# A change to a kernel

A Trainium2 kernel in raw Bass. Each change is traced through the code before it is run; then its result is given, and at the end why.

## The inputs

From the reference program:

~~~python
D_MODEL = 1024
BATCH = 1
SEQ = 1024
DEPTH = 1
DEC_BATCH = 1
DEC_SEQ = 1024
PAST_LEN = 128
MIX_WIDTH = D_MODEL
ATTN_WIDTH = MIX_WIDTH // 2
POOL_WIDTH = MIX_WIDTH - ATTN_WIDTH
HEAD_DIM = 64
N_HEADS = ATTN_WIDTH // HEAD_DIM
N_KV_HEADS = 2
GQA_GROUP = N_HEADS // N_KV_HEADS
KV_WIDTH = N_KV_HEADS * HEAD_DIM
ROT_PAIRS = HEAD_DIM // 4
ROPE_THETA = 10000.0
GRID_W = 64
Q_BLOCK = 128
POOL_WINDOWS = (2, 4, 8, 16)
N_POOL_GROUPS = len(POOL_WINDOWS)
POOL_GROUP_W = POOL_WIDTH // N_POOL_GROUPS
IN_WIDTH = ATTN_WIDTH + 2 * KV_WIDTH + POOL_WIDTH
N_EXPERTS = 16
CAPACITY_FACTOR = 2
D_FF = 2048
LN_EPS = 1e-5
RMS_EPS = 1e-6
ALPHA = (2.0 * DEPTH) ** 0.25
BETA = (8.0 * DEPTH) ** -0.25
kernel_name = "hybrid_attn_pool_ec_moe_encoder"
_drawn_inputs = setup_inputs
def setup_inputs(seed: int = 0) -> dict:
    key = jax.random.key(seed)
    ks = jax.random.split(key, 20)
    f32 = jnp.float32
    nrm = lambda k, shape, s: jax.random.normal(k, shape, f32) * s
    return {
        "x_prompt": jax.random.normal(ks[0], (BATCH, SEQ, D_MODEL), f32),
        "x_sample": jax.random.normal(ks[1], (DEC_BATCH, DEC_SEQ, D_MODEL), f32),
        "ln_in_g": 1.0 + nrm(ks[2], (D_MODEL,), 0.02),
        "ln_in_b": nrm(ks[3], (D_MODEL,), 0.02),
        "w_in": nrm(ks[4], (DEPTH, D_MODEL, IN_WIDTH), D_MODEL ** -0.5),
        "q_norm_g": 1.0 + nrm(ks[5], (DEPTH, HEAD_DIM), 0.02),
        "k_norm_g": 1.0 + nrm(ks[6], (DEPTH, HEAD_DIM), 0.02),
        "w_pool": nrm(ks[7], (DEPTH, N_POOL_GROUPS, POOL_GROUP_W, POOL_GROUP_W), POOL_GROUP_W ** -0.5),
        "pool_scale": 1.0 + nrm(ks[8], (DEPTH, POOL_WIDTH), 0.02),
        "w_out": nrm(ks[9], (DEPTH, MIX_WIDTH, D_MODEL), BETA * MIX_WIDTH ** -0.5),
        "ln1_g": 1.0 + nrm(ks[10], (DEPTH, D_MODEL), 0.02),
        "ln1_b": nrm(ks[11], (DEPTH, D_MODEL), 0.02),
        "w_router": nrm(ks[12], (DEPTH, D_MODEL, N_EXPERTS), D_MODEL ** -0.5),
        "w_gate": nrm(ks[13], (DEPTH, N_EXPERTS, D_MODEL, D_FF), D_MODEL ** -0.5),
        "w_up": nrm(ks[14], (DEPTH, N_EXPERTS, D_MODEL, D_FF), D_MODEL ** -0.5),
        "w_down": nrm(ks[15], (DEPTH, N_EXPERTS, D_FF, D_MODEL), BETA * D_FF ** -0.5),
        "ln2_g": 1.0 + nrm(ks[16], (DEPTH, D_MODEL), 0.02),
        "ln2_b": nrm(ks[17], (DEPTH, D_MODEL), 0.02),
    }
def setup_inputs(seed=0):
    import zlib
    import numpy as np
    out = dict(_drawn_inputs(seed))
    spreads = {}
    factors = {'ln_in_b': 2.867,
     'q_norm_g': 8.0,
     'k_norm_g': 8.0,
     'pool_scale': 7.677,
     'ln1_g': 2.688,
     'ln1_b': 2.755,
     'ln2_g': 2.855,
     'ln2_b': 2.874}
    for name, (base, spread) in spreads.items():
        noise = np.random.default_rng([zlib.crc32(name.encode()), seed]).standard_normal(out[name].shape)
        drawn = base * np.exp(spread * noise) if base else spread * noise
        out[name] = __import__('jax').numpy.asarray(drawn.astype(out[name].dtype))
    for name, factor in factors.items():
        out[name] = (out[name] * factor).astype(out[name].dtype)
    return out
~~~

## The kernel

This version passes the check below. Parts that the changes do not touch are left out, as marked.

~~~python
import numpy as np
from contextlib import ExitStack
import concourse.bass as bass
from concourse import mybir
def encoder_layer(nc, x, ln_in_g, ln_in_b, w_in, qk_gain, w_pool, pool_scale, w_out, ln1_g, ln1_b, w_router,
                  w_gate, w_up, w_down, ln2_g, ln2_b, rope_cos, rope_sin, pool_edge, eye, out):
    f32, f32r, u32 = mybir.dt.float32, mybir.dt.float32r, mybir.dt.uint32
    ALU, ACT, AX = mybir.AluOpType, mybir.ActivationFunctionType, mybir.AxisListType
    P = 128
    TOK, D = x.shape
    GROUPS = 2
    SEQ = TOK // GROUPS
    KD = D // P
    HD = 64
    HEADS, KVH = 8, 2
# ... lines 16 to 20 left out
    PAD = max(WINDOWS) // 2
    NW = len(WINDOWS)
    E, _, F = w_gate.shape
    KF = F // P
    CAP = 2 * SEQ // E
    LN_EPS, RMS_EPS, ALPHA = 1e-5, 1e-6, 2.0 ** 0.25
    TILES = TOK // P
    GT = SEQ // P
    def dram(name, shape, dt=f32):
        return nc.dram_tensor(name, shape, dt, kind="Internal").ap()
# ... lines 31 to 37 stand in the diff
    ctx = ExitStack()
    with ctx:
        def sem(name):
            return ctx.enter_context(nc.semaphore(name))
        def alloc(stack):
# ... lines 43 to 52 stand in the diff
            body(0, True, False)
            with eng.Fori(1, n - 1) as i:
                body(i, False, False)
            body(n - 1, False, True)
        sb = alloc(ctx)
# ... lines 58 to 67 left out
        sb, pb = alloc(sa), palloc(sa)
        PAIRS = TILES // 2
# ... lines 70 to 83 left out
        qkv = sb("qkv", [P, 2, KVH, KVC])
# ... lines 85 to 93 left out
        sb = alloc(keep)
        SLOTS = KVH * GROUPS
        QH = HEADS // KVH
        QC = QH * HD
        PAIR_H = QH // 2
        mix_at = sb("mix_at", [P, KVH, PAIR_H, TOK])
        mix_pl = sb("mix_pl", [P, NW, TOK])
        sB = ExitStack()
        sb, pb = alloc(sB), palloc(sB)
# ... lines 103 to 113 stand in the diff
        prob = sb("prob", [P, 2, SEQ])
        pt_h = sb("pt_h", [P, 2, GT, QB], f32r)
        pt_l = sb("pt_l", [P, 2, GT, QB], f32r)
        o_hl = sb("o_hl", [P, 2, QB])
        at_tok = sb("at_tok", [P, GT, 2 * HD])
        nmax = sb("nmax", [P, 2])
        rsum = sb("rsum", [P, 2 * GT])
        rinv = sb("rinv", [P, 2 * GT])
        ident_r = sb("ident_r", [P, P], f32r)
# ... lines 123 to 129 left out
        ps_s = [pb(f"ps_s{i}", [P, SEQ]) for i in range(2)]
        ps_t = [pb(f"ps_t{i}", [P, 4, P]) for i in range(2)]
        ps_pv = pb("ps_pv", [P, 512])
        ps_m = pb("ps_m", [P, 4, P])
        sB.close()
        sc = ExitStack()
        sb, pb = alloc(sc), palloc(sc)
# ... lines 137 to 163 left out
        sb, pb = alloc(se), palloc(se)
# ... lines 165 to 180 left out
        GOFF = 32
# ... lines 182 to 205 left out
        scat = [sem(f"scat{g}") for g in range(GROUPS)]
        sf = ExitStack()
        sb = alloc(sf)
        FR = 4
# ... lines 210 to 222 left out
        def used(e, c):
            if c < NUP:
                return gu_done, KF * e + 2 * (c // 2) + 2
# ... lines 226 to 233 stand in the diff
        m_full, m_free = sem("m_full"), sem("m_free")
        u_in, m_ready, pm_done, pl_ready = sem("u_in"), sem("m_ready"), sem("pm_done"), sem("pl_ready")
        pool_self = sem("pool_self")
# ... lines 237 to 263 stand in the diff
        win_hi, win_lo = sem("win_hi"), sem("win_lo")
        var_ready, sd_ready, xln_ready = sem("var_ready"), sem("sd_ready"), sem("xln_ready")
        xln_st = [sem(f"xln_st{i}") for i in range(2)]
        xt_done, xt_hi, xt_lo = sem("xt_done"), sem("xt_hi"), sem("xt_lo")
        q_done, kv_done, u_done = sem("q_done"), sem("kv_done"), sem("u_done")
        ss_ready, rms_sd = sem("ss_ready"), sem("rms_sd")
# ... lines 270 to 276 stand in the diff
        block = ctx.enter_context(nc.Block())
        @block.sync
        def _(sp):
            sp.dma_start(xin[:, 0, :], x[0:P, :]).then_inc(x_in[0], 16)
            sp.dma_start(xin[:, 1, :], x[P:2 * P, :]).then_inc(x_in[1], 16)
            for dst, src in ((ident[:, :], eye), (gain_b[:, 0, :], ln_in_g), (gain_b[:, 1, :], ln_in_b),
# ... lines 283 to 285 left out
                sp.dma_start(dst, src).then_inc(const_in, 16)
            for k in range(KD):
                if k >= RAW:
# ... lines 289 to 295 stand in the diff
                    rows = [bass.ds(at(sp, j * (2 * P) + k * P), P) for k in range(4)] if not (last_b and hf == 1) else \
                        [bass.ds(j * (2 * P) + k * P, P) for k in range(2)]
                    for tt in range(2):
                        sp.wait_ge(xln_ready, 2 * j + tt + 1)
                        sp.dma_start(xln_d[rows[tt], :], xln[:, tt, :]).then_inc(xln_st[tt], 16)
                        if not (last_b and hf == 1):
                            sp.dma_start(xin[:, tt, :], x[rows[2 + tt], :]).then_inc(x_in[tt], 16)
                    for tt in range(2):
                        sp.wait_ge(v_ready, 2 * j + tt + 1)
# ... lines 305 to 317 stand in the diff
                             (edge_t[:, :, :, :], pool_edge.rearrange("p (w s n) -> p w s n", w=NW, s=2)),
# ... lines 319 to 333 stand in the diff
                sp.dma_start(dst, src).then_inc(c_const, 16)
            for k in range(KM):
# ... lines 336 to 340 left out
            def stage_c(b, first, last_b):
                rows = [bass.ds(at(sp, (2 * b + k) * P), P) for k in range(2 if last_b else 4)]
                for sl in range(2):
                    i = 2 * b + sl
                    if not last_b:
                        sp.wait_ge(r_ready, 2 * i + 2)
                        sp.dma_start(res[:, sl, :], xln_d[rows[2 + sl], :]).then_inc(res_in[sl], 16)
                    sp.wait_ge(h_ready, i + 1)
                    sp.dma_start(h_d[rows[sl], :], hid[:, sl, :]).then_inc(h_st[sl], 16)
                    sp.wait_ge(acc_ready, i + 1)
                    sp.dma_start(acc_d[rows[sl], :], acc[:, sl, :]).then_inc(acc_st[sl], 16)
# ... lines 352 to 388 left out
        def _(pe):
            def stage_a(b, first, last_b):
                for hf in range(2):
# ... lines 392 to 404 left out
                    for tt in range(2):
# ... lines 406 to 408 left out
                        for ps, c0, c1, done in ((ps_q, 0, AW, q_done), (ps_kv, AW, QKVW, kv_done)):
# ... lines 410 to 412 left out
                            for k in range(KD):
# ... lines 414 to 417 left out
                                for n, (a, w) in enumerate(((xt_h, win_h), (xt_h, win_l), (xt_l, win_h))):
                                    last = nc.tensor.matmul(ps[:, 0:c1 - c0], a[:, hf, k, t], w[:, k, c0:c1],
                                                            start=k == 0 and n == 0, stop=k == KD - 1 and n == 2)
                            last.then_inc(done, 1)
                    for cp in range(2):
                        if not start:
                            pe.wait_ge(u_ready, 2 * j - 1 + cp)
                        for c in range(2):
                            c0 = QKVW + (2 * cp + c) * P
                            for k in range(KD):
                                for n, (w, a) in enumerate(((win_h, xt_h), (win_h, xt_l), (win_l, xt_h))):
                                    last = nc.tensor.matmul(ps_u[cp][:, c, :], w[:, k, c0:c0 + P], a[:, hf, k, :],
                                                            start=k == 0 and n == 0, stop=k == KD - 1 and n == 2)
                        last.then_inc(u_done, 1)
            steps(pe, PAIRS // 2, stage_a)
# ... lines 433 to 468 stand in the diff
                        if not (first and t == 0):
                            pe.wait_ge(pt_lo, 2 * (NSTEP * s + t) + r - 1)
                        for c in range(4):
                            k = 4 * r + c
                            last = nc.tensor.transpose(ps_t[r][:, c, :], prob[:, t % 2, k * P:(k + 1) * P], ident[:, :])
                        last.then_inc(t_done, 1)
# ... lines 475 to 481 stand in the diff
                        for n, pt in enumerate((pt_h, pt_l)):
                            last = nc.tensor.matmul(ps_pv[:, 0:QB], v_hl[:, k, :], pt[:, b % 2, k, :],
                                                    start=k == 0 and n == 0, stop=k == GT - 1 and n == 1)
                    last.then_inc(pv_done, 1)
                def add_halves(b):
                    pe.wait_ge(o_ready, NQB * s + b + 1)
                    m_turn(("add", b))
                    for c in range(2):
                        last = nc.tensor.matmul(ps_m[:, c, 0:HD], o_hl[:, b % 2, c * P:(c + 1) * P], ident2[:, :],
                                                start=True, stop=True)
                    last.then_inc(m_full, 1)
                def back(b):
                    m_turn(("back", b))
                    for c in range(2):
# ... lines 496 to 520 stand in the diff
                if n >= 2:
                    pe.wait_ge(pl_ready, n - 1)
                for c in range(SEQ // 512):
                    last = nc.tensor.matmul(ps_s[n % 2][:, c * 512:(c + 1) * 512], wp_sb[:, w, :],
                                            mix_pl[:, w, g * SEQ + c * 512:g * SEQ + (c + 1) * 512], start=True, stop=True)
                last.then_inc(pm_done, 1)
            stage_end(pe, 2)
            pe.wait_ge(c_const, 48)
            def out_proj(i, sl, c, start, first_tile):
# ... lines 530 to 533 left out
                for k in range(KM):
                    if first_tile and c == 0:
                        pe.wait_ge(wo_lo, k + 1)
                    cols = slice(c * 512, (c + 1) * 512)
                    for n, (a, w) in enumerate(((mx_h, wo_h), (mx_h, wo_l), (mx_l, wo_h))):
                        last = nc.tensor.matmul(ps_o[sl][:, cols], a[:, sl, k, :], w[:, k, cols],
                                                start=k == 0 and n == 0, stop=k == KM - 1 and n == 2)
                last.then_inc(o_done, 1)
# ... lines 542 to 635 left out
        def _(act):
            act.wait_ge(eps_set, 1)
            def ln_in_sd(j):
                for tt in range(2):
                    act.wait_ge(var_ready, 2 * j + tt + 1)
                    nc.scalar.activation(sd[:, tt, :], mv[:, tt, 1:2], ACT.Sqrt, bias=eps[:, 0:1]).then_inc(sd_ready, 1)
            def stage_a(b, first, last_b):
                for hf in range(2):
                    j = 2 * b + hf
                    start = first and hf == 0
                    for tt in range(2):
# ... lines 647 to 650 left out
                        nc.scalar.activation(xt_h[:, hf, :, tt * P:(tt + 1) * P], ps_xt[tt][:, :, :], ACT.Copy).then_inc(xt_hi, 1)
                    for tt in range(2):
# ... lines 653 to 655 left out
                            act.wait_ge(ss_ready, i)
                        nc.scalar.activation(sq[:, 0:AW], ps_q[:, :], ACT.Square)
# ... lines 658 to 664 stand in the diff
                        nc.scalar.activation(rn[:, tt, 0:HEADS + KVH], ss[:, tt, 0:HEADS + KVH], ACT.Sqrt,
                                             bias=eps[:, 1:2], scale=1.0 / HD).then_inc(rms_sd, 1)
                    if not (last_b and hf == 1):
                        ln_in_sd(j + 1)
                    row = at(act, j * (2 * P))
                    for cp in range(2):
# ... lines 671 to 673 left out
                        nc.scalar.activation(ust[:, hf, 2 * cp:2 * cp + 2, :], ps_u[cp][:, :, :], ACT.Copy).then_inc(u_ready, 1)
                    act.wait_ge(u_ready, 2 * j + 2)
                    act.dma_start(ut_d[:, :, bass.ds(row, 2 * P)].rearrange("w p t -> p w t"),
                                  ust[:, hf, :, :]).then_inc(u_st[hf], 16)
            ln_in_sd(0)
            for k in range(KD):
                act.wait_ge(win_in[k % RAW], 16 * (k // RAW + 1))
                nc.scalar.activation(win_h[:, k, :], win_raw[:, k % RAW, :], ACT.Copy).then_inc(win_hi, 1)
# ... lines 682 to 712 stand in the diff
                        act.wait_ge(t_done, 2 * (NSTEP * s + t) + r + 1)
                        if t % 2 == 0 and r == 0 and not (first and b < 2):
# ... lines 715 to 750 stand in the diff
                act.wait_ge(b_const, 80)
                nc.scalar.activation(mix_pl[:, w, g * SEQ:(g + 1) * SEQ], ps_s[n % 2][:, :], ACT.Identity,
                                     scale=psc[:, w:w + 1]).then_inc(pl_ready, 1)
            stage_end(act, 2)
            def mix_hi(i, sl, start):
                if not start:
                    act.wait_ge(o_done, 2 * i - 2)
                cols = bass.ds(at(act, i * P), P)
                nc.scalar.activation(mx_h[:, sl, 0:NW, :], mix_at.rearrange("p v j t -> p (v j) t")[:, :, cols], ACT.Copy)
                nc.scalar.activation(mx_h[:, sl, NW:KM, :], mix_pl[:, :, cols], ACT.Copy).then_inc(mx_hi, 1)
            mix_hi(0, 0, True)
            for k in range(KM):
                act.wait_ge(wo_in[k % 2], 16 * (k // 2 + 1))
                nc.scalar.activation(wo_h[:, k, :], wo_raw[:, k % 2, :], ACT.Copy).then_inc(wo_hi, 1)
            def logit_copy(i):
                act.wait_ge(l_done, i + 1)
                nc.scalar.activation(logits[:, bass.ds(i, 1), :], ps_l[:, 0:E].unsqueeze(1), ACT.Copy).then_inc(l_ready, 1)
            def ht_copy(i, start):
# ... lines 769 to 771 left out
                nc.scalar.activation(ht[:, :, :], ps_ht[:, :, :], ACT.Copy).then_inc(ht_ready, 1)
# ... lines 773 to 835 left out
        def _(dve):
# ... lines 837 to 863 left out
            def stage_a(b, first, last_b):
                for hf in range(2):
                    j = 2 * b + hf
                    start = first and hf == 0
                    for tt in range(2):
                        i = 2 * j + tt
                        dve.wait_ge(xt_hi, i + 1)
                        nc.vector.tensor_tensor(xt_l[:, hf, :, tt * P:(tt + 1) * P], ps_xt[tt][:, :, :],
                                                xt_h[:, hf, :, tt * P:(tt + 1) * P].bitcast(f32), ALU.subtract).then_inc(xt_lo, 1)
                    for tt in range(2):
# ... lines 874 to 876 left out
                        nc.vector.reduce_sum(ss[:, tt, 0:H], sq[:, :].rearrange("p (h c) -> p h c", c=HD), axis=AX.X).then_inc(ss_ready, 1)
# ... lines 878 to 885 left out
                        nc.vector.tensor_tensor(qn[:, tt, AW:QKW].rearrange("p (h c) -> p h c", c=HD),
                                                ps_kv[:, 0:KVW].rearrange("p (h c) -> p h c", c=HD),
                                                rn[:, tt, HEADS:H].unsqueeze(2).to_broadcast([P, KVH, HD]),
# ... lines 889 to 893 left out
            ln_in_apply(0, True)
            for k in range(KD):
# ... lines 896 to 913 stand in the diff
                        dve.wait_ge(pt_hi, 2 * (NSTEP * s + t) + r + 1)
# ... lines 915 to 938 stand in the diff
                dve.wait_ge(mx_hi, i + 1)
                nc.vector.tensor_tensor(mx_l[:, sl, 0:NW, :], mix_at.rearrange("p v j t -> p (v j) t")[:, :, cols],
                                        mx_h[:, sl, 0:NW, :].bitcast(f32), ALU.subtract)
                nc.vector.tensor_tensor(mx_l[:, sl, NW:KM, :], mix_pl[:, :, cols],
                                        mx_h[:, sl, NW:KM, :].bitcast(f32), ALU.subtract).then_inc(mx_lo, 1)
            mix_lo(0, 0)
            for k in range(KM):
                dve.wait_ge(wo_hi, k + 1)
                nc.vector.tensor_tensor(wo_l[:, k, :], wo_raw[:, k % 2, :], wo_h[:, k, :].bitcast(f32),
                                        ALU.subtract).then_inc(wo_lo, 1)
# ... lines 949 to 1065 left out
        def _(pool):
            pool.wait_ge(const_in, 96)
            def stage_a(b, first, last_b):
                for hf in range(2):
                    j = 2 * b + hf
                    start = first and hf == 0
                    for tt in range(2):
# ... lines 1073 to 1080 left out
                        for s in range(2):
                            sn = sin_t[:, bass.ds(i, 1), :].rearrange("p t (a s c) -> p t a s c", s=2, c=16)[:, :, :, s, :]
# ... lines 1083 to 1085 left out
                        cs = cos_t[:, bass.ds(i, 1), :]
                        nc.gpsimd.tensor_tensor(qn3, qn3, cs.to_broadcast([P, H, HD]), ALU.mult)
# ... lines 1088 to 1094 stand in the diff
                                                           rot[:, c0:c1].rearrange("p (v c) -> p v c", v=KVH), ALU.add)
                        last.then_inc(roped, 1)
            steps(pool, PAIRS // 2, stage_a)
            stage_end(pool, 1)
            nc.gpsimd.memset(upad[:, 0:PAD], 0.0)
            nc.gpsimd.memset(upad[:, PAD + SEQ:], 0.0)
            def split_q(n):
                s, h = divmod(n, QH)
# ... lines 1103 to 1109 stand in the diff
                nc.gpsimd.tensor_tensor(q_hl[:, n % 2, :, HD:P], q, q_hl[:, n % 2, :, 0:HD].bitcast(f32),
                                        ALU.subtract).then_inc(q_split, 1)
            def pool_window(n):
                g, w = divmod(n, NW)
                if n:
                    pool.wait_ge(m_ready, n)
                pool.dma_start(upad[:, PAD:PAD + SEQ], ut_d[w, :, g * SEQ:(g + 1) * SEQ]).then_inc(u_in, 16)
                pool.wait_ge(u_in, 16 * n + 16)
                src, n_in, width = upad, SEQ + 2 * PAD, 1
                for k in range(w + 1):
# ... lines 1120 to 1123 left out
                    src, width = dst, 2 * width
# ... lines 1125 to 1191 left out
    rows = lambda v: np.ascontiguousarray(np.broadcast_to(v, (128, v.shape[-1])))
# ... lines 1193 to 1195 left out
    col = np.tile(np.arange(grid_w), seq // grid_w).astype(np.float32)[:, None] * inv.astype(np.float32)
# ... lines 1197 to 1229 left out
~~~

## The check

Each version is built for the chip and then run in the instruction-level simulator with its race detector on. The run must end, and the outputs must be finite and agree with the reference within bounds. A version can fail by a data race, a semaphore race, a deadlock, NaN or inf, wrong values, a read of memory that it has not written, or a refusal by the build. The simulator fills memory that was never written with NaN and refuses most reads of bytes that still belong to an earlier tile. The race detector takes semaphore waits and drains, with what follows from them, as order. Queue order serves between TensorE's matmuls and transposes, except in the row-tile case below; on another engine it does not order a compute instruction's write after an earlier compute instruction's read, whatever the distance. It also counts as data races, when nothing orders them, two engines on one PSUM bank and 32-partition quadrant, reads included; two matmuls from different row tiles of one tiling mode into one bank and quadrant; and two Pool instructions in which different Q7 cores both read or both write the same 16 partitions, the cores being counted from each operand's start partition. A wait on an engine's compute instruction covers its earlier compute instructions. Most reads of SBUF or PSUM bytes last written under another tensor's name are refused, padding included.

## Change 1, to the kernel above

~~~diff
--- before.py
+++ after.py
@@ -31,7 +31,8 @@
     xln_d = dram("xln_d", (TOK, D))
     KVC = AW // KVH + 2 * HD
     q_d = dram("q_d", (KVH * TOK, AW // KVH))
-    kv_d = dram("kv_d", (KVH * TOK, 2 * HD))
+    k_d = dram("k_d", (KVH * TOK, HD))
+    v_d = dram("v_d", (KVH * TOK, HD))
     ut_d = dram("ut_d", (NW, P, TOK))
     h_d = dram("h_d", (TOK, D))
     acc_d = dram("acc_d", (TOK, D))
@@ -43,10 +44,6 @@
             return lambda name, shape, dt=f32: stack.enter_context(nc.sbuf_tensor(name, shape, dt))
         def palloc(stack):
             return lambda name, shape, dt=f32: stack.enter_context(nc.psum_tensor(name, shape, dt))
-        def some_steps(eng, n, body):
-            body(0, True)
-            with eng.Fori(1, n) as i:
-                body(i, False)
         def at(eng, value):
             return value if isinstance(value, int) else eng.snap(value)
         def steps(eng, n, body):
@@ -103,11 +100,12 @@
         QB = 2 * P
         NQB = QH * SEQ // QB
         q_raw = sb("q_raw", [P, GT, QC])
-        kv_raw = sb("kv_raw", [P, GT, 2 * HD])
+        k_raw = sb("k_raw", [P, GT, HD])
+        v_raw = sb("v_raw", [P, GT, HD])
         kd_h = sb("kd_h", [P, GT, P], f32r)
         kd_l = sb("kd_l", [P, GT, P], f32r)
-        kt_h = sb("kt_h", [P, SEQ], f32r)
-        kt_l = sb("kt_l", [P, SEQ], f32r)
+        kt_h = sb("kt_h", [P, 2 * SEQ], f32r)
+        kt_l = sb("kt_l", [P, 2 * SEQ], f32r)
         v_hl = sb("v_hl", [P, GT, P], f32r)
         q_hl = sb("q_hl", [P, 2, GT, P], f32r)
         qt_hl = sb("qt_hl", [P, 2, SEQ], f32r)
@@ -226,8 +224,8 @@
             return dn_done, (KF // 2) * e + (c - NUP) + 1
         stage_over = sem("stage_over")
         ident_ready = sem("ident_ready")
-        b_const, q_in, kv_in = sem("b_const"), sem("q_in"), sem("kv_in")
-        k_hi, kv_split = sem("k_hi"), sem("kv_split")
+        b_const, q_in, k_in, v_in = sem("b_const"), sem("q_in"), sem("k_in"), sem("v_in")
+        k_hi, k_split, v_hi, v_split = sem("k_hi"), sem("k_split"), sem("v_hi"), sem("v_split")
         q_split = sem("q_split")
         s_done, max_ready, exp_ready, t_done = sem("s_done"), sem("max_ready"), sem("exp_ready"), sem("t_done")
         pt_hi, pt_lo, pv_done, o_ready = sem("pt_hi"), sem("pt_lo"), sem("pv_done"), sem("o_ready")
@@ -237,27 +235,41 @@
         def stage_end(eng, n):
             eng.drain().then_inc(stage_over, 1)
             eng.wait_ge(stage_over, 5 * n)
-        turns = [("K", 0, r) for r in range(GT // 4)] + [("K", 1, r) for r in range(GT // 4)]
-        turns += [("Q", 0, r) for r in range(GT // 4)]
         NSTEP = QH * GT
+        k_turn_at = {6: (0, 0), 8: (0, 1), 22: (1, 0), 24: (1, 1)}
         q_turn_at = {3: 0, 5: 1}
-        def after_step(t):
-            pv = t // 2 - 1 if t % 2 == 0 and 2 <= t <= NSTEP else None
-            add = (t - 3) // 2 if t % 2 == 1 and 3 <= t <= NSTEP + 1 else None
-            back = (t - 4) // 2 if t % 2 == 0 and 4 <= t <= NSTEP + 2 else None
+        def before_step(t, last):
+            found = []
+            if t in k_turn_at and not last:
+                found.append(("K", *k_turn_at[t]))
+            if t < NSTEP and t % GT in q_turn_at and not (last and t // GT + 1 == QH):
+                found.append(("Q", (t // GT + 1) % QH, q_turn_at[t % GT]))
+            return found
+        def after_step(t, start):
+            pv = t // 2 - 1 if t % 2 == 0 else None
+            add = (t - 3) // 2 if t % 2 == 1 else None
+            back = (t - 4) // 2 if t % 2 == 0 and t >= 2 else None
             if back is not None and (back // (NQB // QH)) % 2 == 0:
                 back = None
-            return pv, add, back
-        for t in range(NSTEP + 3):
-            pv, add, back = after_step(t)
-            if t < NSTEP and t % GT in q_turn_at and t // GT + 1 < QH:
-                turns.append(("Q", t // GT + 1, q_turn_at[t % GT]))
-            if add is not None:
-                turns.append(("add", add))
-            if back is not None:
-                turns.append(("back", back))
-        turn = {what: n for n, what in enumerate(turns)}
-        TURNS = len(turns)
+            return tuple(None if b is not None and b < 0 and start else b for b in (pv, add, back))
+        def turns_of(last):
+            found = []
+            for t in range(NSTEP + (3 if last else 0)):
+                found += before_step(t, last)
+                _, add, back = after_step(t, False)
+                found += [("add", add)] if add is not None else []
+                found += [("back", back)] if back is not None else []
+            return {what: n for n, what in enumerate(found)}
+        turn_mid, turn_last = turns_of(False), turns_of(True)
+        TURNS = len(turn_mid)
+        first_turns = [("K", 0, 0), ("K", 0, 1), ("K", 1, 0), ("K", 1, 1), ("Q", 0, 0), ("Q", 0, 1)]
+        TURN0 = len(first_turns) - 2
+        def turn_no(s, last, what):
+            return TURNS * s + TURN0 + (turn_last if last else turn_mid)[what]
+        def q_turn(s, first, last, h):
+            if h == 0:
+                return len(first_turns) - 1 if first else turn_no(s - 1, False, ("Q", 0, 1))
+            return turn_no(s, last, ("Q", h, 1))
         const_in = sem("const_in")
         x_in = [sem(f"x_in{i}") for i in range(2)]
         win_in = [sem(f"win_in{i}") for i in range(RAW)]
@@ -270,7 +282,8 @@
         qn_ready, v_ready, roped = sem("qn_ready"), sem("v_ready"), sem("roped")
         u_ready = sem("u_ready")
         q_st = [sem(f"q_st{i}") for i in range(2)]
-        kv_st = [sem(f"kv_st{i}") for i in range(2)]
+        k_st = [sem(f"k_st{i}") for i in range(2)]
+        v_st = [sem(f"v_st{i}") for i in range(2)]
         u_st = [sem(f"u_st{i}") for i in range(2)]
         eps_set = sem("eps_set")
         stage_a_read = sem("stage_a_read")
@@ -289,7 +302,8 @@
                     sp.wait_ge(win_lo, k - RAW + 1)
                 sp.dma_start(win_raw[:, k % RAW, :], w_in[k * P:(k + 1) * P, :]).then_inc(win_in[k % RAW], 16)
             q_t = q_d.rearrange("(v t) c -> v t c", v=KVH)
-            kv_t = kv_d.rearrange("(v t) c -> v t c", v=KVH)
+            k_t = k_d.rearrange("(v t) c -> v t c", v=KVH)
+            v_t = v_d.rearrange("(v t) c -> v t c", v=KVH)
             def stage_a(b, first, last_b):
                 for hf in range(2):
                     j = 2 * b + hf
@@ -305,13 +319,16 @@
                         sp.wait_ge(roped, 2 * j + tt + 1)
                         sp.dma_start(q_t[:, rows[tt], :].rearrange("v p c -> p v c"),
                                      qkv[:, tt, :, 0:KVC - 2 * HD]).then_inc(q_st[tt], 16)
-                        sp.dma_start(kv_t[:, rows[tt], :].rearrange("v p c -> p v c"),
-                                     qkv[:, tt, :, KVC - 2 * HD:KVC]).then_inc(kv_st[tt], 16)
+                        sp.dma_start(k_t[:, rows[tt], :].rearrange("v p c -> p v c"),
+                                     qkv[:, tt, :, KVC - 2 * HD:KVC - HD]).then_inc(k_st[tt], 16)
+                        sp.dma_start(v_t[:, rows[tt], :].rearrange("v p c -> p v c"),
+                                     qkv[:, tt, :, KVC - HD:KVC]).then_inc(v_st[tt], 16)
             steps(sp, PAIRS // 2, stage_a)
             for tt in range(2):
                 sp.wait_ge(xln_st[tt], 16 * PAIRS)
                 sp.wait_ge(q_st[tt], 16 * PAIRS)
-                sp.wait_ge(kv_st[tt], 16 * PAIRS)
+                sp.wait_ge(k_st[tt], 16 * PAIRS)
+                sp.wait_ge(v_st[tt], 16 * PAIRS)
                 sp.wait_ge(u_st[tt], 8 * PAIRS)
             stage_end(sp, 1)
             for dst, src in ((ident2[0:HD, :], eye[0:HD, 0:HD]), (ident2[HD:P, :], eye[0:HD, 0:HD]),
@@ -319,15 +336,30 @@
                              (wp_sb[:, :, :], w_pool.rearrange("w c d -> c w d")),
                              (psc[:, :], pool_scale)):
                 sp.dma_start(dst, src).then_inc(b_const, 16)
-            def stage_b(s, first):
+            def load_k(s, first):
                 rows = bass.ds(at(sp, s * SEQ), SEQ)
                 if not first:
-                    sp.wait_ge(kv_split, 4 * s)
-                sp.dma_start(kv_raw[:, :, :], kv_d[rows, :].rearrange("(t p) c -> p t c", p=P)).then_inc(kv_in, 16)
+                    sp.wait_ge(k_split, 2 * s)
+                sp.dma_start(k_raw[:, :, :], k_d[rows, :].rearrange("(t p) c -> p t c", p=P)).then_inc(k_in, 16)
+            def load_v(s, first):
+                rows = bass.ds(at(sp, s * SEQ), SEQ)
+                if not first:
+                    sp.wait_ge(v_split, s)
+                sp.dma_start(v_raw[:, :, :], v_d[rows, :].rearrange("(t p) c -> p t c", p=P)).then_inc(v_in, 16)
+            def load_q(s, first):
+                rows = bass.ds(at(sp, s * SEQ), SEQ)
                 if not first:
                     sp.wait_ge(q_split, QH * s)
                 sp.dma_start(q_raw[:, :, :], q_d[rows, :].rearrange("(t p) c -> p t c", p=P)).then_inc(q_in, 16)
-            some_steps(sp, SLOTS, stage_b)
+            load_k(0, True)
+            load_q(0, True)
+            load_v(0, True)
+            def stage_b(s, first, last_s):
+                if not last_s:
+                    load_k(s + 1, False)
+                    load_v(s + 1, False)
+                    load_q(s + 1, False)
+            steps(sp, SLOTS, stage_b)
             stage_end(sp, 2)
             for dst, src in ((wr_sb[:, :, :], w_router.rearrange("(k p) e -> p k e", p=P)),
                              (gain_b[:, 0, :], ln1_g), (gain_b[:, 1, :], ln1_b)):
@@ -433,36 +465,42 @@
             stage_end(pe, 1)
             pe.wait_ge(b_const, 80)
             pe.wait_ge(ident_ready, 1)
-            def stage_b(s, first):
+            def through_m(number, what, s):
+                if what[0] == "K":
+                    _, lo, r = what
+                    src = (kd_h, kd_l)[lo]
+                    pe.wait_ge(k_split, 2 * s + 2)
+                else:
+                    _, h, r = what
+                    src = q_hl[:, h % 2, :, :]
+                    pe.wait_ge(q_split, QH * s + h + 1)
+                if not isinstance(number, int) or number > 0:
+                    pe.wait_ge(m_free, number)
+                for c in range(4):
+                    last = nc.tensor.transpose(ps_m[:, c, :].bitcast(f32r), src[:, 4 * r + c, :], ident_r[:, :])
+                last.then_inc(m_full, 1)
+            def scores(s, t, kt_at, early, q_number):
+                h = t // GT
+                if t % GT == 0:
+                    pe.wait_ge(m_free, q_number + 1)
+                if not early:
+                    pe.wait_ge(exp_ready, NSTEP * s + t - 1)
+                q = qt_hl[:, h % 2, (t % GT) * P:(t % GT + 1) * P]
+                for c in range(SEQ // 512):
+                    k = bass.ds(kt_at + c * 512, 512)
+                    cols = slice(c * 512, (c + 1) * 512)
+                    nc.tensor.matmul(ps_s[t % 2][:, cols], q, kt_h[:, k], start=True, stop=False)
+                    last = nc.tensor.matmul(ps_s[t % 2][:, cols], q, kt_l[:, k], start=False, stop=True)
+                last.then_inc(s_done, 1)
+            for n, what in enumerate(first_turns):
+                through_m(n, what, 0)
+            scores(0, 0, 0, True, q_turn(0, True, False, 0))
+            scores(0, 1, 0, True, None)
+            def stage_b(s, first, last_s):
+                here = (s % 2) * SEQ
+                there = SEQ - here
                 def m_turn(what):
-                    n = turn[what]
-                    if not (first and n == 0):
-                        pe.wait_ge(m_free, TURNS * s + n)
-                pe.wait_ge(kv_split, 4 * s + 2)
-                for lo, kd in enumerate((kd_h, kd_l)):
-                    for r in range(GT // 4):
-                        m_turn(("K", lo, r))
-                        for c in range(4):
-                            last = nc.tensor.transpose(ps_m[:, c, :].bitcast(f32r), kd[:, 4 * r + c, :], ident_r[:, :])
-                        last.then_inc(m_full, 1)
-                def q_transposes(h, r):
-                    pe.wait_ge(q_split, QH * s + h + 1)
-                    m_turn(("Q", h, r))
-                    for c in range(4):
-                        last = nc.tensor.transpose(ps_m[:, c, :].bitcast(f32r), q_hl[:, h % 2, 4 * r + c, :], ident_r[:, :])
-                    last.then_inc(m_full, 1)
-                def scores(t):
-                    h = t // GT
-                    if t % GT == 0:
-                        pe.wait_ge(m_free, TURNS * s + turn[("Q", h, 1)] + 1)
-                    if not (first and t < 2):
-                        pe.wait_ge(exp_ready, NSTEP * s + t - 1)
-                    q = qt_hl[:, h % 2, (t % GT) * P:(t % GT + 1) * P]
-                    for c in range(SEQ // 512):
-                        cols = slice(c * 512, (c + 1) * 512)
-                        nc.tensor.matmul(ps_s[t % 2][:, cols], q, kt_h[:, cols], start=True, stop=False)
-                        last = nc.tensor.matmul(ps_s[t % 2][:, cols], q, kt_l[:, cols], start=False, stop=True)
-                    last.then_inc(s_done, 1)
+                    pe.wait_ge(m_free, turn_no(s, last_s, what))
                 def transposes(t):
                     pe.wait_ge(exp_ready, NSTEP * s + t + 1)
                     for r in range(2):
@@ -475,7 +513,7 @@
                 def values(b):
                     pe.wait_ge(pt_lo, 2 * (NSTEP * s + 2 * b + 2))
                     if b == 0:
-                        pe.wait_ge(kv_split, 4 * s + 4)
+                        pe.wait_ge(v_split, s + 1)
                     if not (first and b == 0):
                         pe.wait_ge(o_ready, NQB * s + b)
                     for k in range(GT):
@@ -496,25 +534,24 @@
                         i = (2 * b + c) % GT
                         last = nc.tensor.transpose(ps_m[:, c, :], at_tok[:, i, :], ident[:, :])
                     last.then_inc(m_full, 1)
-                for r in range(2):
-                    q_transposes(0, r)
-                scores(0)
-                scores(1)
-                for t in range(NSTEP + 3):
+                for t in range(NSTEP + (3 if last_s else 0)):
                     if t < NSTEP:
                         if t + 2 < NSTEP:
-                            scores(t + 2)
+                            scores(s, t + 2, here, False, q_turn(s, first, last_s, (t + 2) // GT))
+                        elif not last_s:
+                            scores(s + 1, t + 2 - NSTEP, there, False, q_turn(s + 1, False, None, 0))
+                        for what in before_step(t, last_s):
+                            ahead = what[0] == "K" or what[1] == 0
+                            through_m(turn_no(s, last_s, what), what, s + 1 if ahead else s)
                         transposes(t)
-                        if t % GT in q_turn_at and t // GT + 1 < QH:
-                            q_transposes(t // GT + 1, q_turn_at[t % GT])
-                    pv, add, bk = after_step(t)
+                    pv, add, bk = after_step(t, first)
                     if pv is not None:
                         values(pv)
                     if add is not None:
                         add_halves(add)
                     if bk is not None:
                         back(bk)
-            some_steps(pe, SLOTS, stage_b)
+            steps(pe, SLOTS, stage_b)
             for n in range(GROUPS * NW):
                 g, w = divmod(n, NW)
                 pe.wait_ge(m_ready, n + 1)
@@ -658,7 +695,7 @@
                         act.wait_ge(kv_done, i + 1)
                         nc.scalar.activation(sq[:, AW:QKW], ps_kv[:, 0:KVW], ACT.Square)
                         if not start:
-                            act.wait_ge(kv_st[tt], 16 * j)
+                            act.wait_ge(v_st[tt], 16 * j)
                         nc.scalar.activation(qkv[:, tt, :, KVC - HD:KVC],
                                              ps_kv[:, KVW:2 * KVW].rearrange("p (v c) -> p v c", c=HD), ACT.Copy).then_inc(v_ready, 1)
                         act.wait_ge(ss_ready, i + 1)
@@ -682,31 +719,40 @@
             steps(act, PAIRS // 2, stage_a)
             stage_end(act, 1)
             nc.scalar.activation(ident_r[:, :], ident[:, :], ACT.Copy).then_inc(ident_ready, 1)
-            def stage_b(s, first):
-                act.wait_ge(kv_in, 16 * s + 16)
+            def k_hi_copy(s):
+                act.wait_ge(k_in, 16 * s + 16)
+                for d in range(2):
+                    last = nc.scalar.activation(kd_h[:, :, d * HD:(d + 1) * HD], k_raw[:, :, :], ACT.Copy)
+                last.then_inc(k_hi, 1)
+            def v_hi_copy(s, first):
+                act.wait_ge(v_in, 16 * s + 16)
                 if not first:
                     act.wait_ge(pv_done, NQB * s)
-                for d in range(2):
-                    last = nc.scalar.activation(kd_h[:, :, d * HD:(d + 1) * HD], kv_raw[:, :, 0:HD], ACT.Copy)
-                last.then_inc(k_hi, 1)
-                nc.scalar.activation(v_hl[:, :, 0:HD], kv_raw[:, :, HD:2 * HD], ACT.Copy).then_inc(k_hi, 1)
-                def full(what):
-                    act.wait_ge(m_full, TURNS * s + turn[what] + 1)
-                for lo, kt in enumerate((kt_h, kt_l)):
-                    for r in range(2):
-                        full(("K", lo, r))
-                        nc.scalar.activation(kt[:, r * 512:(r + 1) * 512], ps_m[:, :, :].bitcast(f32), ACT.Copy).then_inc(m_free, 1)
-                def q_copy(h, r):
-                    full(("Q", h, r))
-                    nc.scalar.activation(qt_hl[:, h % 2, r * 512:(r + 1) * 512], ps_m[:, :, :].bitcast(f32), ACT.Copy,
-                                         scale=HD ** -0.5).then_inc(m_free, 1)
-                def exp(t):
-                    act.wait_ge(max_ready, NSTEP * s + t + 1)
-                    if not (first and t < 2):
-                        act.wait_ge(t_done, 2 * (NSTEP * s + t - 1))
-                    i = t % (2 * GT)
-                    nc.scalar.activation(prob[:, t % 2, :], ps_s[t % 2][:, :], ACT.Exp, bias=nmax[:, t % 2:t % 2 + 1],
-                                         accum_out=rsum[:, i:i + 1]).then_inc(exp_ready, 1)
+                nc.scalar.activation(v_hl[:, :, 0:HD], v_raw[:, :, :], ACT.Copy).then_inc(v_hi, 1)
+            def from_m(number, what, kt_at):
+                act.wait_ge(m_full, number + 1)
+                src = ps_m[:, :, :].rearrange("p c t -> p (c t)")
+                if what[0] == "K":
+                    _, lo, r = what
+                    nc.scalar.activation((kt_h, kt_l)[lo][:, bass.ds(kt_at + r * 512, 512)], src, ACT.Copy).then_inc(m_free, 1)
+                else:
+                    _, h, r = what
+                    last = nc.scalar.activation(qt_hl[:, h % 2, r * 512:(r + 1) * 512], src, ACT.Copy, scale=HD ** -0.5)
+                    last.then_inc(m_free, 1)
+            def exp(s, t, early):
+                act.wait_ge(max_ready, NSTEP * s + t + 1)
+                if not early:
+                    act.wait_ge(t_done, 2 * (NSTEP * s + t - 1))
+                i = t % (2 * GT)
+                nc.scalar.activation(prob[:, t % 2, :], ps_s[t % 2][:, :], ACT.Exp, bias=nmax[:, t % 2:t % 2 + 1],
+                                     accum_out=rsum[:, i:i + 1]).then_inc(exp_ready, 1)
+            k_hi_copy(0)
+            for n, what in enumerate(first_turns):
+                from_m(n, what, 0)
+            v_hi_copy(0, True)
+            exp(0, 0, True)
+            exp(0, 1, True)
+            def stage_b(s, first, last_s):
                 def hi(t):
                     b = t // 2
                     for r in range(2):
@@ -715,36 +761,34 @@
                             act.wait_ge(pv_done, NQB * s + b - 1)
                         nc.scalar.activation(pt_h[:, b % 2, 4 * r:4 * r + 4, (t % 2) * P:(t % 2 + 1) * P],
                                              ps_t[r][:, :, :], ACT.Copy).then_inc(pt_hi, 1)
-                for r in range(2):
-                    q_copy(0, r)
-                exp(0)
-                exp(1)
-                if not first:
-                    col = at(act, s * SEQ + (s // 2) * SEQ * (PAIR_H - 1) * GROUPS)
-                else:
-                    col = 0
+                there = at(act, SEQ - (s % 2) * SEQ)
+                col = at(act, s * SEQ + (s // 2) * (2 * SEQ))
+                col_before = 0 if first else at(act, s * SEQ - SEQ + ((s - 1) // 2) * (2 * SEQ))
                 mix = mix_at.rearrange("p v j t -> p (v j t)")
-                for t in range(NSTEP + 3):
+                for t in range(NSTEP + (3 if last_s else 0)):
                     if t < NSTEP:
+                        for what in before_step(t, last_s):
+                            from_m(turn_no(s, last_s, what), what, there)
                         hi(t)
                         if t + 2 < NSTEP:
-                            exp(t + 2)
-                        if t % GT in q_turn_at and t // GT + 1 < QH:
-                            q_copy(t // GT + 1, q_turn_at[t % GT])
-                    pv, add, bk = after_step(t)
+                            exp(s, t + 2, False)
+                        elif not last_s:
+                            exp(s + 1, t + 2 - NSTEP, False)
+                        if t == 3 and not last_s:
+                            k_hi_copy(s + 1)
+                    pv, add, bk = after_step(t, first)
                     if pv is not None:
                         act.wait_ge(pv_done, NQB * s + pv + 1)
-                        if not (first and pv < 2):
-                            act.wait_ge(m_full, TURNS * s + (turn[("add", pv - 2)] if pv >= 2 else
-                                                             turn[("add", NQB - 2 + pv)] - TURNS) + 1)
                         nc.scalar.activation(o_hl[:, pv % 2, :], ps_pv[:, 0:QB], ACT.Copy).then_inc(o_ready, 1)
+                        if pv == -1:
+                            v_hi_copy(s, False)
                     if bk is not None:
-                        full(("back", bk))
-                        pair, qb = divmod(bk, 2 * GT // 2)
+                        act.wait_ge(m_full, turn_no(s, last_s, ("back", bk)) + 1)
+                        pair, qb = divmod(bk % NQB, GT)
                         off = pair * TOK + (qb % (GT // 2)) * QB
-                        nc.scalar.activation(mix[:, bass.ds(col + off, QB)],
+                        nc.scalar.activation(mix[:, bass.ds((col if bk >= 0 else col_before) + off, QB)],
                                              ps_m[:, 0:2, :].rearrange("p c t -> p (c t)"), ACT.Copy).then_inc(m_free, 1)
-            some_steps(act, SLOTS, stage_b)
+            steps(act, SLOTS, stage_b)
             for n in range(GROUPS * NW):
                 g, w = divmod(n, NW)
                 act.wait_ge(pm_done, n + 1)
@@ -896,18 +940,24 @@
                 split_w(k)
             steps(dve, PAIRS // 2, stage_a)
             stage_end(dve, 1)
-            def stage_b(s, first):
-                dve.wait_ge(k_hi, 2 * s + 1)
+            def k_lo_sub(s):
+                dve.wait_ge(k_hi, s + 1)
                 for d in range(2):
-                    nc.vector.tensor_tensor(kd_l[:, :, d * HD:(d + 1) * HD], kv_raw[:, :, 0:HD],
-                                            kd_h[:, :, d * HD:(d + 1) * HD].bitcast(f32), ALU.subtract).then_inc(kv_split, 1)
-                dve.wait_ge(k_hi, 2 * s + 2)
-                nc.vector.tensor_tensor(v_hl[:, :, HD:2 * HD], kv_raw[:, :, HD:2 * HD],
-                                        v_hl[:, :, 0:HD].bitcast(f32), ALU.subtract).then_inc(kv_split, 2)
-                def row_max(t):
-                    dve.wait_ge(s_done, NSTEP * s + t + 1)
-                    nc.vector.reduce_max(nmax[:, t % 2:t % 2 + 1], ps_s[t % 2][:, :], axis=AX.X,
-                                         negate=True).then_inc(max_ready, 1)
+                    nc.vector.tensor_tensor(kd_l[:, :, d * HD:(d + 1) * HD], k_raw[:, :, :],
+                                            kd_h[:, :, d * HD:(d + 1) * HD].bitcast(f32), ALU.subtract).then_inc(k_split, 1)
+            def v_lo_sub(s):
+                dve.wait_ge(v_hi, s + 1)
+                nc.vector.tensor_tensor(v_hl[:, :, HD:2 * HD], v_raw[:, :, :], v_hl[:, :, 0:HD].bitcast(f32),
+                                        ALU.subtract).then_inc(v_split, 1)
+            def row_max(s, t):
+                dve.wait_ge(s_done, NSTEP * s + t + 1)
+                nc.vector.reduce_max(nmax[:, t % 2:t % 2 + 1], ps_s[t % 2][:, :], axis=AX.X,
+                                     negate=True).then_inc(max_ready, 1)
+            k_lo_sub(0)
+            row_max(0, 0)
+            row_max(0, 1)
+            v_lo_sub(0)
+            def stage_b(s, first, last_s):
                 def lo(t):
                     b = t // 2
                     for r in range(2):
@@ -915,24 +965,28 @@
                         cols = slice((t % 2) * P, (t % 2 + 1) * P)
                         nc.vector.tensor_tensor(pt_l[:, b % 2, 4 * r:4 * r + 4, cols], ps_t[r][:, :, :],
                                                 pt_h[:, b % 2, 4 * r:4 * r + 4, cols].bitcast(f32), ALU.subtract).then_inc(pt_lo, 1)
-                row_max(0)
-                row_max(1)
-                for t in range(NSTEP + 3):
+                for t in range(NSTEP + (3 if last_s else 0)):
                     if t < NSTEP:
                         if t + 2 < NSTEP:
-                            row_max(t + 2)
+                            row_max(s, t + 2)
+                        elif not last_s:
+                            row_max(s + 1, t + 2 - NSTEP)
                         lo(t)
-                    _, add, _ = after_step(t)
+                        if t == 1 and not first:
+                            v_lo_sub(s)
+                        if t == 4 and not last_s:
+                            k_lo_sub(s + 1)
+                    _, add, _ = after_step(t, first)
                     if add is not None:
-                        h, i = add // (GT // 2), (2 * add) % GT
+                        h, i = (add % NQB) // (GT // 2), (2 * add) % GT
                         j = (2 * add) % (2 * GT)
                         nc.vector.reciprocal(rinv[:, j:j + 2], rsum[:, j:j + 2])
                         dve.drain()
-                        dve.wait_ge(m_full, TURNS * s + turn[("add", add)] + 1)
+                        dve.wait_ge(m_full, turn_no(s, last_s, ("add", add)) + 1)
                         nc.vector.tensor_tensor(at_tok[:, i:i + 2, (h % 2) * HD:(h % 2 + 1) * HD], ps_m[:, 0:2, 0:HD],
                                                 rinv[:, j:j + 2].unsqueeze(2).to_broadcast([P, 2, HD]),
                                                 ALU.mult).then_inc(m_free, 1)
-            some_steps(dve, SLOTS, stage_b)
+            steps(dve, SLOTS, stage_b)
             stage_end(dve, 2)
             def mix_lo(i, sl):
                 cols = bass.ds(at(dve, i * P), P)
@@ -1088,7 +1142,7 @@
                         pool.drain()
                         if not start:
                             pool.wait_ge(q_st[tt], 16 * j)
-                            pool.wait_ge(kv_st[tt], 16 * j)
+                            pool.wait_ge(k_st[tt], 16 * j)
                         for dst, c0, c1 in ((qkv[:, tt, :, 0:AW // KVH], 0, AW),
                                             (qkv[:, tt, :, AW // KVH:AW // KVH + HD], AW, QKW)):
                             last = nc.gpsimd.tensor_tensor(dst, qn[:, tt, c0:c1].rearrange("p (v c) -> p v c", v=KVH),
@@ -1103,7 +1157,7 @@
                 pool.wait_ge(q_in, 16 * s + 16)
                 if n >= 2:
                     s2, h2 = divmod(n - 2, QH)
-                    pool.wait_ge(m_full, TURNS * s2 + turn[("Q", h2, 1)] + 1)
+                    pool.wait_ge(m_full, q_turn(s2, s2 == 0, s2 == SLOTS - 1, h2) + 1)
                 q = q_raw[:, :, h * HD:(h + 1) * HD]
                 nc.gpsimd.tensor_copy(q_hl[:, n % 2, :, 0:HD], q)
                 pool.drain()
~~~

### Trace

1. Hunks in order, with SEQ=1024, GT=8, QH=4, NSTEP=32, NQB=16, SLOTS=4, QB=256.
   - DRAM: `kv_d` becomes `k_d` and `v_d`.
   - `some_steps` is removed; stage B now uses `steps`, giving slots 0, then 1 and 2 in the Fori, then 3 as last.
   - SBUF: `kv_raw` becomes `k_raw` and `v_raw`; `kt_h`, `kt_l` double to `2 * SEQ`.
   - Semaphores: `k_in`, `v_in`, `k_split`, `v_hi`, `v_split`, `k_st`, `v_st` replace the joint ones.
   - The `ps_m` turn table is rebuilt: `before_step`, `after_step(t, start)`, `turns_of`, `TURN0`.
   - SP: split stores; loads run one slot ahead.
   - PE: K and first-Q transposes and the first two scores of slot s+1 move into slot s; the three tail steps remain only in the last slot.
   - ACT, DVE: the same shift; the `o_hl` wait on `m_full` is removed; `col_before` is added.
   - Pool: `k_st` wait, and `q_turn` in `split_q`.

2. Space and stores. `kt_h` and `kt_l` grow by 4 KiB each per partition. The printed stage B buffers come to about 167 KiB with the mix tensors, but some allocations are left out, so the total cannot be formed. In stage A, ACT writes the V columns of `qkv` after `v_st[tt] >= 16 * j`, and Pool writes Q and K after `q_st` and `k_st`. SP waits for all of `k_st` and `v_st` before stage 1 ends, so `k_d` and `v_d` are complete before stage B reads them.

3. K path. For slot s+1, `k_hi_copy` runs on ACT at t=3, `k_lo_sub` on DVE at t=4, and PE transposes at t=6, 8, 22, 24 after `k_split >= 2 * s + 2` with s advanced by one. Can `kd_h` be overwritten while PE reads it? ACT has already waited on `m_full` for the preceding K turns, so those transposes are complete. DVE's write of `kd_l` follows `k_hi`, which follows that ACT wait. `load_k(s+1)` waits `k_split >= 2 * (s+1)`, after both readers of the old `k_raw`.

4. `kt` halves. Slot 0 reads columns 0:1024 while `there` = 1024 is written; slot 1 swaps. Are slot s-1's reads of the other half finished? By t=6 ACT has run exps of slot s, whose `max_ready` follows `s_done` of slot s, and a wait on PE covers its earlier matmuls. This overlap is ordered.

5. V path and `o_hl`. At t=0 of slot 1, PE runs `values(-1)`: `pt_lo >= 2*(32*1+0)` = 64, `o_ready >= 15`, buffer -1 % 2 = 1, the same as b=15. ACT then copies `o_hl` and calls `v_hi_copy` behind `pv_done >= 16`; DVE's `v_lo_sub` follows at t=1, and `values(0)` at t=2 waits `v_split >= 2`. For the removed `m_full` wait: `add_halves(pv-2)` sits at step 2pv-1 in PE's queue and `values(pv)` at 2pv+2, so `pv_done` covers the earlier read of `o_hl`.

6. Turn numbers. The first six turns are 0 to 5. In `turn_mid`, add(-1) at t=1 is index 0, back(-1) at t=2 is index 1, Q(1,0) at t=3 is index 2. `TURN0` = 4, so in slot 0, Q(1,0) is number 6, right behind the six, and the two negative turns are dropped by `start`. PE, ACT and DVE all derive their numbers from the same table, so no cycle appears from numbering. Q for the next slot falls at t=27 and 29, before `scores(s + 1, 0)` at t=30. Pool's `q_turn` for n=15 asks for slot 3, h=1, present in `turn_last`.

7. Does every back still happen once per slot? In the old table `back = (t - 4) // 2` ran for t from 4 to 34, with b in 0..3 and 8..11 dropped by the parity test. The kept ones are b=4..7 at t=12, 14, 16, 18 and b=12, 13, 14, 15 at t=28, 30, 32, 34.

   Now a slot that is not last runs `for t in range(NSTEP + (3 if last_s else 0))`, t=0..31. It reaches b=12 at 28 and b=13 at 30. The remaining two must fall in the next slot: b=14 at its t=0 as back(-2), b=15 at its t=2 as back(-1).

   The new line is `back = (t - 4) // 2 if t % 2 == 0 and t >= 2 else None`. At t=2 it gives -1, and (-1 // 4) % 2 = 1, so it is kept. At t=0 it gives None. The parity test would have kept -2 as well, since -2 // 4 = -1. Thus back(14) of slots 0, 1 and 2 is issued by no engine; only slot 3 runs it, at t=32.

8. Does another place do that work? add(14) runs at t=31 and writes `at_tok` rows 4 and 5, so the data exists, but only `back` moves `at_tok` through `ps_m` into `mix_at`. The counts still agree, since PE, ACT and `turns_of` all skip the same turn and `TURN0` subtracts exactly the two remaining negatives. The omission therefore stalls nothing.

9. Which bytes stay unwritten? For b=14, `pair, qb = divmod(14, 8)` = (1, 6), and `off` = 2048 + 2*256 = 2560. For slot 0, `col` = 0, so columns 2560:2816 of `mix`, that is `mix_at[:, 0, 1, 512:768]`. Slot 1 loses `mix_at[:, 0, 1, 1536:1792]`. Slot 2 has col = 2048 + 2048 = 4096, and loses `mix_at[:, 1, 1, 512:768]`. No other stage B line printed writes `mix_at`, and back(-1) covers the neighbouring `off` = 2816 only.

10. Who reads them? In stage C, `mix_hi` copies `mix_at.rearrange("p v j t -> p (v j) t")[:, :, cols]` with `cols` = i*128. Tile i=4 covers tokens 512:640 with all four (v, j), so it touches the unwritten columns of slots 0 and 2. Those bytes were either never written or last written under a stage A tensor's name, hence refused. Lines 85 to 93 are left out, so the placement of `mix_at` cannot be told.

11. Remaining places. Negative indices in `add` are reduced (`add % NQB`, `j` = 14, `i` = 6) and match b=15. `rsum` entries 14 and 15 are read at t=1, and the next exp to write entry 14 comes at t=12. `exp(s + 1, 0)` waits for the transposes of step 30 of slot s through `t_done`. Register expressions such as `(s % 2) * SEQ` in `bass.ds` are unsnapped on PE; the Trainium skill does not say whether that builds, and the verdict does not lean on it.

12. Weighing: the waits traced close, with no race or deadlock found. The certain fault is the lost back(14) in three of four slots, from `t >= 2` excluding t=0 while the tail steps vanish. It is met in stage C at tile 4 by ACT's copy from `mix_at`, on every schedule. The forecast is a read of memory that was not written under that name.

Verdict before the run: it reads memory that it has not written, or goes out of bounds (chance of passing: 4 in 100).

### Result

The version deadlocked.

~~~text
DeadlockException: Deadlock detected!
simulate(): machine quiescent with 7 timeline(s) still parked — deadlock:
  The program has branches, so an instruction said to be still to come may never run.
  Core 0: PE is stuck at I-5454 (EventSemaphore, just before kernel.py:521): pt_lo (Sem175) is 256 and must be >= 260. Everything found on this core that adds to it has run; DVE I-12920 (TensorTensor, kernel.py:966) is the last in program order.
  Core 0: PL is stuck at I-14363 (EventSemaphore, just before kernel.py:1203): stage_over (Sem159) is 8 and must be >= 10. ACT I-10831 (Drain, just before kernel.py:803) would add 1, but comes 18 instructions after I-10804, where ACT is stuck; 11 more instructions would add to it.
  Core 0: SP is stuck at I-326 (DMACopy, kernel.py:366): stage_over (Sem159) is 8 and must be >= 10. PL I-14394 (Drain, just before kernel.py:1208) would add 1, but comes 17 instructions after I-14363, where PL is stuck; 11 more instructions would add to it.
  Core 0: ACT is stuck at I-10804 (Activation, kernel.py:782): pv_done (Sem176) is 64 and must be >= 65. PE I-5470 (Matmult, kernel.py:521) would add 1, but comes 16 instructions after I-5454, where PE is stuck.
  Core 0: DVE is stuck at I-12931 (EventSemaphore, just before kernel.py:994): stage_over (Sem159) is 8 and must be >= 10. PL I-14394 (Drain, just before kernel.py:1208) would add 1, but comes 17 instructions after I-14363, where PL is stuck; 11 more instructions would add to it.
~~~

## Trying a fix

PE waits for `pt_lo` 260 with 256 there. Four slots of 32 steps add two each, so 256 is all. In `values(b)` of slot 3, 2 * (96 + 2 * b + 2) = 260 gives b = 16, but NQB is 16 and the last block is 15. The rewritten `pv = t // 2 - 1 if t % 2 == 0 else None` lost the bound `t <= NSTEP`; the tail step t=34 therefore names block 16. ACT follows the same table and awaits `pv_done` 65. The bound belongs in `after_step`, which both engines read. The rewritten `back` bounds have a second slip, named in step 7: t=0 must give -2, as block 14 of the previous slot. That adds a third negative turn to the table, so `TURN0` must subtract three.

~~~diff
--- before.py
+++ after.py
@@ -247,7 +247,7 @@
             return found
         def after_step(t, start):
-            pv = t // 2 - 1 if t % 2 == 0 else None
+            pv = t // 2 - 1 if t % 2 == 0 and t <= NSTEP else None
             add = (t - 3) // 2 if t % 2 == 1 else None
-            back = (t - 4) // 2 if t % 2 == 0 and t >= 2 else None
+            back = (t - 4) // 2 if t % 2 == 0 else None
             if back is not None and (back // (NQB // QH)) % 2 == 0:
                 back = None
@@ -264,5 +264,5 @@
         TURNS = len(turn_mid)
         first_turns = [("K", 0, 0), ("K", 0, 1), ("K", 1, 0), ("K", 1, 1), ("Q", 0, 0), ("Q", 0, 1)]
-        TURN0 = len(first_turns) - 2
+        TURN0 = len(first_turns) - 3
         def turn_no(s, last, what):
             return TURNS * s + TURN0 + (turn_last if last else turn_mid)[what]
~~~

At t=34 only `back(15)` remains, so PE and ACT leave stage B. Each later slot opens with back(-2), add(-1), back(-1) at indices 0, 1, 2; Q(1,0) at index 3 keeps number 6 in slot 0. At t=0 `m_free` covers add(14), and ACT writes through `col_before`, so `mix_at` becomes whole. The risk is a race that the deadlock hid, or a fault in omitted lines; the traced waits make a pass likely. Chance of passing: 86 in 100.

The patched version passed the check.

The run confirms the patch as a whole: the last slot ends, and the outputs agree with the reference; it was not run on a chip. The patch cures the fault and gives up nothing of the change: the tail still overlaps the next slot. The bound on `pv` and the pair `back` and `TURN0` were not tested apart. That the missing block 14 alone would fail the check is therefore read from the code, not shown.

## Why change 1 failed

A wait passes only if the increments already made and those that can still run bring its count to the value asked. A step index must therefore name only blocks that exist. Before the change, `2 <= t <= NSTEP` in `pv` kept the last slot's t = 34 from naming one past the end; the new last line of `after_step` drops only negative blocks, and only in the first slot.

A chip would hang as well: the debugging page of the Trainium skill names unsatisfiable semaphore waits as a cause.

The second rule concerns `back`: the work of a tail step taken from a slot must be issued elsewhere before it is needed, here in the next slot, and the turn numbers must count it. Formerly each slot ran its own tail.

The trace in hindsight. Step 12 says "no race or deadlock found", but no step evaluated `pv` or `add` in the last slot's tail. Step 7 took only `back` to t = 34, and that in the old table. Step 5 put numbers into `pv` only at its low end, `values(-1)` and `values(0)`, and step 6 checked only turn numbers, which `pv` does not use. The diff of `after_step` drops `t <= NSTEP` for `pv` in plain view. Putting t = 34 into `t // 2 - 1` gives 16 against NQB = 16. The add at t = 33 is 15, so its lost bound does no harm.

The fault of steps 7 to 10 is real in the code: back(14) of slots 0 to 2 is never issued. The patched version mends it. Its effect in stage C was not run, because the deadlock in the last slot of stage B comes earlier. Step 12's "on every schedule" and its ranking therefore fail.

To carry over. When the step range or the index bounds of a software pipeline are rewritten, evaluate every index derived from the step at the first and the final t against the number of blocks, see that each block due is named once, and compare the wait it produces with the total of its increments.
